# Conditioned convolution block, then a routed mixture-of-experts layer with final normalization

A Trainium2 kernel in Tile, and a series of changes to it. Each change is traced through the code, then its result is given.

The kernel first runs a conditioned convolution block over 2048 tokens in four chunks of 512, then routes each token to experts and normalizes the result. Routing writes an entry table to DRAM, and the expert phase walks a fixed list of steps, each a block of table rows for one expert. For a step, `nc.sync` loads table rows and expert weights, `nc.gpsimd` gathers token rows, the tensor engine transposes and multiplies, and the scalar and vector engines split, scale and activate. Weights arrive in six `raw` tiles over five slots: experts with full blocks are split into `h` and `l`, while small blocks read the raw tiles directly. Tile derives the semaphores from tile accesses, and `issue_after`, priorities and code order shape what each queue issues.

## The inputs

The reference program's inputs, by name, type and shape:

~~~text
x: float32 [1, 2048, 1024]
c: float32 [1, 1024]
ada_w: float32 [1, 1024, 6144]
ada_b: float32 [1, 6144]
norm_mix_g: float32 [1, 1024]
norm_ffn_g: float32 [1, 1024]
final_g: float32 [1024]
conv_w_in: float32 [1, 1024, 2048]
conv_b_in: float32 [1, 2048]
conv_w_dw: float32 [1, 31, 1024]
conv_b_dw: float32 [1, 1024]
conv_ln_g: float32 [1, 1024]
conv_ln_b: float32 [1, 1024]
conv_w_out: float32 [1, 1024, 1024]
hgrn_w_in: float32 [0, 1024, 4096]
hgrn_lb_logits: float32 [1, 1024]
hgrn_norm_g: float32 [0, 1024]
hgrn_w_out: float32 [0, 1024, 1024]
pool_w: float32 [0, 4, 256, 256]
pool_b: float32 [0, 1024]
pool_scale: float32 [0, 1024]
sb_w_qkv: float32 [0, 1024, 3072]
sb_w_out: float32 [0, 1024, 1024]
moe_w_rg: float32 [1, 1024, 4]
moe_b_rg: float32 [1, 4]
moe_w_re: float32 [1, 1024, 32]
moe_b_re: float32 [1, 32]
moe_w_gate: float32 [1, 32, 1024, 512]
moe_w_up: float32 [1, 32, 1024, 512]
moe_w_down: float32 [1, 32, 512, 1024]
~~~

## The kernel

This version passes the check below. Parts that the changes do not touch are left out, as marked.

~~~python
import math
from contextlib import ExitStack
import concourse.bass as bass
import concourse.tile as tile
from concourse import mybir
from concourse._compat import with_exitstack
from concourse.bass import ds
F32 = mybir.dt.float32
F16 = mybir.dt.float16
F32R = mybir.dt.float32r
BF16 = mybir.dt.bfloat16
I32 = mybir.dt.int32
U32 = mybir.dt.uint32
AF = mybir.ActivationFunctionType
OP = mybir.AluOpType
AX = mybir.AxisListType
PSUM = bass.MemoryType.PSUM
DRAM = bass.MemoryType.DRAM
P = 128
T = 2048
D = 1024
KD = D // P
F = 512
KF = F // P
E = 32
OUT_ROWS = T + P
G = 4
EG = 8
NT = T // P
CH = 512
N = [512, 512, 512, 512]
NCH = len(N)
NS = NCH * KD
PIECES = [(c, 0, n) for c, n in enumerate(N)]
PIECES[-1:] = [(len(N) - 1, h * N[-1] // 2, N[-1] // 2) for h in range(2)]
T0 = [sum(N[:c]) for c in range(NCH)]
TPC = [n // P for n in N]
W = 31
HALO = W - 1
EPS = 1e-6
PROFILE = ([(3, 32), (3, 0), (2, 64), (2, 32), (2, 0), (1, 64), (1, 64)] + [(1, 32)] * 6 + [(1, 0)] * 9
           + [(0, 64)] * 8 + [(0, 32)] * 2)
EARLY = 2
EREST = PROFILE[0][1]
NEARLY = EARLY * 128 + EREST
NRB = T // P
NOV = T * 2 // P + E
def order():
    small = [p for p in range(E) if not PROFILE[p][0]]
    large = [p for p in range(E) if PROFILE[p][0] and p != LATE]
    steps, ahead = [], AHEAD
    def add(p, b):
        nonlocal ahead
        steps.append((p, b))
        rows = 128 if b >= 0 else PROFILE[p][1]
        ahead += {128: 17.0, 64: 11.5, 32: 6.5}[rows] - 3.0
    while large or small:
        p = None
        if large and (ahead <= 0 or not small or 0 in large):
            p = large.pop(0 if ahead <= LARGE or 0 in large or len(large) < 2 else -1)
        elif small:
            add(small[0], -1)
            ahead -= 17.5
            small.pop(0)
            continue
        n, r = PROFILE[p]
        for b in ([-1] if r else []) + [*range(n)]:
            if b > 0 and (p or b >= EARLY):
                while small and ahead > 0:
                    add(small.pop(0), -1)
                    ahead -= 17.5
            add(p, b)
        ahead -= 17.5
        if not p:
            ahead = AHEAD
    return steps + [(LATE, b) for b in range(PROFILE[LATE][0])]
LATE = 1
assert PROFILE[LATE][1] == 0
AHEAD, LARGE = 0.0, -5.0
ORDER = order()
RAWB, HLB = 5, 12
FIRSTL = 1
MOE_URGENT = 600
TAPS = [[(0, 18)] * 3 + [(2, 13)] * 5, [(2, 14)] * KD, [(1, 16)] * KD, [(2, 14)] * 5 + [(4, 7)] * 3]
MAXQ = max(q for t in TAPS for q, _ in t)
RW = CH + 4 * (MAXQ - 1)
WPB, WRB, UPB = 8, 1, 4
TMPB = {"nT": 1, "yo": 1, "acc2": 2, "prod": 3}
BANKS = {"po": 1, "pa": 1, "pg": 1, "tr": 2, "lg": 1, "acc": 1, "out": 1}
LAG_DW, LAG_LN, LAG_OUT = 1, 2, 3
DELAY = 2
AFT = (3, 4)
FIRST_AFTER = 2
URGENT = 1500
COLS = {}
_n = 0
for _name, _w in (("c", KD), ("adab", 48), ("gm", KD), ("gf", KD), ("b_in", 16), ("b_dw", KD),
                  ("ln_g", KD), ("ln_b", KD), ("w_dw", KD * W), ("w_pe", KD * 4 * MAXQ), ("w_r", KD * 36), ("prof", 3)):
    COLS[_name] = (_n, _n + _w)
    _n += _w
NCOLS = _n
class Ring:
    def __init__(s, pool, name, n, *a):
        s.pools, s.next = [pool(f"{name}{i}", 1, *a) for i in range(n)], 0
    def tile(s, shape, dt, name):
        s.next += 1
        return s.pools[(s.next - 1) % len(s.pools)].tile(shape, dt, tag="t", name=name)
@with_exitstack
def moe_kernel(ctx, tc, x, cols, ada, fing, w_in, w_out, b_r, wgu, wd, out):
    nc = tc.nc
    V, S, Q = nc.vector, nc.scalar, nc.gpsimd
    const = ctx.enter_context(tc.tile_pool(name="const", bufs=1, reuse_waits="tile"))
    dram = ctx.enter_context(tc.tile_pool(name="dram", bufs=1, space=DRAM))
    x2acc = dram.tile([T + P, D], F32, name="x2acc")
    x1n_d = dram.tile([T, D], F32, name="x1n_d")
    wi_d = dram.tile([2, KD, 2, P, 4 * 256], F32, name="wi_d")
    wo_d = dram.tile([2, KD, P, D], F32, name="wo_d")
    g2_d = dram.tile([1, D], F32, name="g2_d")
    u_d = dram.tile([KD, P, HALO + T], F32, name="u_d")
    tab_d = dram.tile([E * P * NRB, 3], I32, name="tab_d")
    ov_d = dram.tile([NOV, 3], I32, name="ov_d")
    tabv = tab_d[:].rearrange("(e o b) c -> e o b c", o=P, b=NRB)
    p1 = ExitStack()
    def ct(shape, dt=F32, name=None):
        return const.tile(shape, dt, name=name)
    colt = ct([P, NCOLS], name="colt")
    with tc.high_priority(offset=3 * URGENT):
        nc.sync.dma_start(colt[:], cols)
    def col(name):
        a, b = COLS[name]
        return colt[:, a:b]
    ident = ct([P, P], name="ident")
    ones_f = ct([E, P], name="ones_f")
    prof = col("prof")[:E, :]
    upper = ct([P, P], BF16, name="upper")
    ones_bf = ct([P, P], BF16, name="ones_bf")
    sel = ct([P, 1], name="sel")
    iota_row = ct([P, P], name="iota_row")
    eps_t = ct([P, 1], name="eps_t")
    mhalf = ct([P, 8], name="mhalf")
    pcol = ct([P, 1], name="pcol")
    V.memset(eps_t[:], EPS)
    V.memset(mhalf[:], -0.5)
    V.memset(ones_bf[:], 1.0)
    Q.iota(iota_row[:], pattern=[[1, P]], base=0, channel_multiplier=0,
           allow_small_or_imprecise_dtypes=True)
    Q.iota(pcol[:], pattern=[[0, 1]], base=0, channel_multiplier=1,
           allow_small_or_imprecise_dtypes=True)
    V.tensor_scalar(ident[:], iota_row[:], pcol[:], None, op0=OP.is_equal)
    V.tensor_scalar(upper[:], iota_row[:], pcol[:], None, op0=OP.is_gt)
    V.memset(ones_f[:], 1.0)
    pint = ct([P, 1], I32, name="pint")
    V.tensor_copy(pint[:], pcol[:])
    pgrp = {}
    for m in (2, 4):
        pi = ct([P, 1], I32, name=f"pi{m}")
        pgrp[m] = ct([P, 1], name=f"pgrp{m}")
        V.tensor_scalar(pi[:], pint[:], (P // m).bit_length() - 1, None, op0=OP.arith_shift_right)
        V.tensor_copy(pgrp[m][:], pi[:])
    V.memset(sel[:], 0.0)
    for g in range(4):
        V.memset(sel[32 * g:32 * g + 1, :], 1.0)
    modc = ct([P, 48], name="modc")
    A1 = ct([P, KD], name="A1")
    A2 = ct([P, KD], name="A2")
    bh = ct([P, 16], name="bh")
    V.tensor_scalar(bh[:], col("b_in"), 0.5, None, op0=OP.mult)
    ca = ct([P, KD], name="ca")
    S.activation(ca[:], col("c"), AF.Silu)
    cst = ct([P, 36], name="cst")
    Cpre = ct([P, E], BF16, name="Cpre")
    V.memset(Cpre[:], 0.0)
    e0 = ct([P, 2], name="e0")
    oh0 = ct([P, E], name="oh0")
    E0 = ct([1, 1], I32, name="E0")
    desc = ct([P, EG], name="desc")
    V.tensor_scalar(desc[:], iota_row[:, :EG], -1.0, float(EG), op0=OP.mult, op1=OP.add)
    def pool(name, bufs=1, stack=None, **kw):
        return (stack or p1).enter_context(tc.tile_pool(name=name, bufs=bufs, reuse_waits="tile", **kw))
    c1 = pool("c1")
    wdp = pool("wdp")
    c2 = pool("c2")
    sm = pool("sm", 2)
    grp = [pool("grp1")]
    sp = {tag: pool("sp_" + tag, n) for tag, n in TMPB.items()}
# ... lines 186 to 199 left out
    wr2 = c1.tile([P, KD, 64], F32, name="wr2")
    two = c1.tile([P, 36], F32, name="two")
    V.tensor_tensor(two[:], ident[:, :36], ident[:, 64:100], op=OP.add)
    halo = c0.tile([P, KD, HALO], F32, name="halo")
    V.memset(halo[:], 0.0)
    ent = c2.tile([P, NT, 2, 3], I32, name="ent")
    Q.iota(ent[:].rearrange("p i q c -> p i (q c)"), pattern=[[P, NT], [0, 6]], base=0, channel_multiplier=1)
    ini = c0.tile([P, NRB, 3], I32, name="ini")
    V.memset(ini[:].bitcast(F32), 0.0)
    Q.iota(ini[:, :, 1], pattern=[[0, NRB]], base=T, channel_multiplier=1)
    ebase = c2.tile([P, E], F32, name="ebase")
    V.tensor_scalar(ebase[:], iota_row[:, :E], float(P * NRB), None, op0=OP.mult)
    euler = c2.tile([P, 4 * (G + 1)], F32, name="euler")
    V.memset(euler[:], math.e)
    def urgent(offset=URGENT):
        return tc.high_priority(offset=offset)
    def group(name, slot):
        return grp[slot].tile([P, 4, D], F32, tag="grp", name=name)
    def bank(tag, name):
        return ps[tag].tile([P, 512], F32, tag=tag, name=name)
    def tmp(tag, name, shape=(P, 512), dt=F32):
        return sp[tag].tile(list(shape), dt, tag=tag, name=name)
    def raw(name, early):
        pool, tag = (zp, "zz") if early else (wr, name)
        return pool.tile([P, D], F32, tag=tag, name=name)
    def rsqrt(dst, src, n, scale, tag="ms"):
        m = sm.tile([P, 4], F32, tag=tag, name="ms")
        V.tensor_scalar(m[:, :n], src, scale, EPS, op0=OP.mult, op1=OP.add)
        Q.tensor_tensor(dst, m[:, :n], mhalf[:, :n], op=OP.pow)
    ca32 = c0.tile([P, KD, 32], F32, name="ca32")
    V.tensor_copy(ca32[:], ca[:, :, None].to_broadcast([P, KD, 32]))
    def mod_block(b, early, banks=("out", "out")):
        with urgent():
            if banks[0] == "po":
                r = wp.tile([P, D], F32, tag="w", name="adar")
            else:
                r = raw("adar", early)
            nc.sync.dma_start(r[:], ada[b])
            pb = bank(banks[0], "modps")
            for k in range(KD):
                q = k % 4
                nc.tensor.matmul(pb[32 * q:32 * q + 32, :P], ca32[:, k, :], r[:, k * P:(k + 1) * P],
                                 start=(k < 4), stop=(k >= 4), tile_position=(0, 32 * q))
            m = r[:, :P]
            S.activation(m, pb[:, :P], AF.Copy)
            pb2 = bank(banks[1], "modc_ps")
            nc.tensor.matmul(pb2[:, 0:1], m, sel[:], start=True, stop=True)
            V.tensor_tensor(modc[:, b:b + 1], pb2[:, 0:1], col("adab")[:, b:b + 1], op=OP.add)
    hT = {}
    def prep_load(c):
        xs = group("xs", c == 1)
        t0 = T0[c] // P
        if c == 1:
            with tc.issue_after(u_stores[2].ins):
                nc.sync.dma_start(xs[:, :TPC[c], :], x[T0[c]:T0[c] + N[c], :].rearrange("(i p) d -> p i d", p=P))
        elif c == 0:
            for i in range(TPC[c]):
                nc.sync.dma_start(xs[:, i, :], x[(t0 + i) * P:(t0 + i + 1) * P, :])
        else:
            nc.sync.dma_start(xs[:, :TPC[c], :], x[T0[c]:T0[c] + N[c], :].rearrange("(i p) d -> p i d", p=P))
        return xs
    def prep_norm(c, xs):
        with urgent():
            ss = sm.tile([P, 4], F32, tag="ss", name="ss")
            rs = sm.tile([P, 4], F32, tag="rs", name="rs")
            for i in range(TPC[c]):
                junk = tmp("nT", "junk", (P, D), BF16)
                S.activation(junk[:], xs[:, i, :], AF.Square, accum_out=ss[:, i:i + 1])
            rsqrt(rs[:, :TPC[c]], ss[:, :TPC[c]], TPC[c], 1.0 / D)
            for i in range(TPC[c]):
                S.activation(xs[:, i, :], xs[:, i, :], AF.Copy, scale=rs[:, i:i + 1])
    def parts(a):
        return a.rearrange("p (i q) -> p i q", q=P)
    def split(v, h, l):
        S.activation(h, v, AF.Copy)
        V.tensor_tensor(l, v, h.bitcast(F32), op=OP.subtract)
    def prep_tr(c, xs, k):
        with urgent():
            n = N[c]
            pb = bank("tr", "xT")
            for i in range(TPC[c]):
                nc.tensor.transpose(pb[:, i * P:(i + 1) * P], xs[:, i, k * P:(k + 1) * P], ident[:])
            h = hp[f"hh{k}"].tile([P, CH], F32R, name="hh", tag="h")
            l = hp[f"hl{k}"].tile([P, CH], F32R, name="hl", tag="h")
            v = xs[:, :TPC[c], k * P:(k + 1) * P]
            S.activation(v, parts(pb[:, :n]), AF.Identity, bias=modc[:, k:k + 1], scale=A1[:, k:k + 1])
            split(v, parts(h[:, :n]), parts(l[:, :n]))
            hT[k] = (h, l)
    def w_unit(c, src, dst, priority=1500):
        with urgent(priority):
            h = wp.tile([P, D], F32R, tag="w", name="wh")
            l = wp.tile([P, D], F32R, tag="w", name="wl")
# ... lines 292 to 301 left out
            return h, l
    def gemm(po, w, xx, n):
        for k in range(KD):
            xh, xl = xx[k]
            wh, wl = (w[m][:, k * P:(k + 1) * P] if len(w) == 2 else w[2 * m + k // 4][:, k % 4 * P:(k % 4 + 1) * P]
                      for m in range(2))
            nc.tensor.matmul(po[:, :n], wh, xh[:, :n], start=(k == 0), stop=False)
            nc.tensor.matmul(po[:, :n], wh, xl[:, :n], start=False, stop=False)
            nc.tensor.matmul(po[:, :n], wl, xh[:, :n], start=False, stop=(k == KD - 1))
    def w_last(j):
        if j < KD // 2:
            return w_unit(NCH - 1, None, (wo_d[0, j], wo_d[1, j]), 1)
        w = []
        for m, tag in enumerate(("hh", "hl")):
            for h in range(2):
                t = hp[f"{tag}{2 * j + h - KD}"].tile([P, CH], F32R, name="wlast", tag="h")
                nc.sync.dma_start(t[:].bitcast(F32), wo_d[m, j][:, h * 512:(h + 1) * 512])
                w.append(t)
        return w
    u_stores = {}
    def conv_in(c, j):
        n = N[c]
        u = up.tile([P, HALO + CH], F32, tag="u", name="u")
# ... lines 325 to 339 left out
    d32 = sm.tile([P, 32], F32, tag="d32", name="d32", bufs=1)
# ... lines 341 to 346 left out
    def pe_taps(c, j, acc):
# ... lines 348 to 350 left out
        if c * KD + j == NS - 1:
            last = group("R", 0)[:].rearrange("p i d -> p (i d)")
            R = last[:, 4 * (D - RW):].rearrange("p (g w) -> p g w", g=4)
            Wd = last[:, 4 * (D - RW) - 128 * MAXQ:4 * (D - RW)].rearrange("p (q c) -> p q c", c=32)
        else:
            R = rp.tile([P, 4, RW], F32, tag="R", name="R")
            Wd = wdp.tile(shw, F32, tag="Wd", name="Wd")
# ... lines 358 to 368 left out
    def dw(c, j, u):
        n = N[c]
        wdw = col("w_dw")[:, j * W:(j + 1) * W]
        acc = None
        if TAPS[c][j][0]:
            acc = bank("pg" if c * KD + j == NS - 1 else "acc", "acc")
            pe_taps(c, j, acc)
        t0 = 4 * TAPS[c][j][0]
        t1 = t0 + TAPS[c][j][1]
        acc2 = tmp("acc2", "acc2")
        first = None
        for m, k in enumerate(range(t1, W)):
            pr = tmp("prod", "prod")
            S.activation(pr[:, :n], u[:, k:k + n], AF.Copy, scale=wdw[:, k:k + 1])
            if m == 0:
                first = pr
            elif m == 1:
                Q.tensor_tensor(acc2[:, :n], first[:, :n], pr[:, :n], op=OP.add)
            else:
                Q.tensor_tensor(acc2[:, :n], acc2[:, :n], pr[:, :n], op=OP.add)
        y = yp.tile([P, 512], F32, tag="y", name="y")
        with urgent(URGENT // 2):
            k = t0
            if acc is None:
                V.tensor_scalar(y[:, :n], u[:, k:k + n], wdw[:, k:k + 1], None, op0=OP.mult)
            else:
                V.scalar_tensor_tensor(y[:, :n], u[:, k:k + n], wdw[:, k:k + 1], acc[:, :n], op0=OP.mult, op1=OP.add)
        for k in range(t0 + 1, t1):
            V.scalar_tensor_tensor(y[:, :n], u[:, k:k + n], wdw[:, k:k + 1], y[:, :n], op0=OP.mult, op1=OP.add)
        V.scalar_tensor_tensor(y[:, :n], y[:, :n], col("b_dw")[:, j:j + 1], acc2[:, :n], op0=OP.add, op1=OP.add)
        return y
    def shared(c, kind, make):
        if (c, kind) not in kept:
            kept[c, kind] = make()
        return kept[c, kind]
    kept = {}
    def layer_norm(c, o, n, ys):
        with urgent():
            i0, ni = o // P, n // P
            mv = sm.tile([P, 4, 2], F32, tag="mv", name="mv")
            t = shared(c, "t", lambda: group("t", 0))
            for i in range(i0, i0 + ni):
                st = sm.tile([P, 2, 6], F32, tag="st", name="st")
# ... lines 412 to 420 left out
                rstd = sm.tile([P, 1], F32, tag="rstd", name="rstd")
                nmr = sm.tile([P, 1], F32, tag="nmr", name="nmr")
# ... lines 423 to 426 left out
            for k in range(KD):
# ... lines 428 to 430 left out
                zz = shared(c, f"z{k}", lambda: zp.tile([P, 2, CH], F32R, tag="zz", name="zz"))
# ... lines 432 to 436 left out
    def conv_out_load(c, o, n):
        if (c, o, n) == PIECES[-2]:
            xr = xq.tile([P, n // P, D], F32, name="xr")[:]
        else:
            xr = group("xr", 1)[:, :n // P, :]
        for i in range(n // P):
            nc.sync.dma_start(xr[:, i, :], x[T0[c] + o + i * P:T0[c] + o + (i + 1) * P, :])
        return xr, bank("lg" if o == 0 else "acc", "lg")
    def conv_out(c, o, n, j, z, xr, lg):
        end = c == NCH - 1
        w = wlast[j] if end else w_unit(c, w_out[j], (wo_d[0, j], wo_d[1, j]))
# ... lines 448 to 465 left out
    def finish(c, o, n, xr, lg):
# ... lines 467 to 469 left out
        ss = sm.tile([P, 4], F32, tag="ss", name="ss2")
        rs = sm.tile([P, 4], F32, tag="rs", name="rs2")
# ... lines 472 to 478 left out
        L = sm.tile([P, 4, 36], F32, tag="L", name="L")
# ... lines 480 to 488 left out
    def router_bank(c, o):
        return "acc" if c == NCH - 2 else "tr" if (c, o) == PIECES[-2][:2] else "out"
    def first_max(dst, src, mx, n, w):
        shp = [P, n, w]
        V.tensor_tensor(dst, src, mx[:, :, None].to_broadcast(shp), op=OP.is_equal)
        V.tensor_tensor(dst, dst, desc[:, None, EG - w:].to_broadcast(shp), op=OP.mult)
        m = sm.tile([P, 4], F32, tag="fm", name="fm")
        V.tensor_reduce(m[:, :n], dst, axis=AX.X, op=OP.max)
        V.tensor_tensor(dst, dst, m[:, :n, None].to_broadcast(shp), op=OP.is_equal)
    def routing(c, o, nt, L):
        n = nt // P
        L = L[:, :n, :]
        def st(shape, name, dt=F32):
            return rt4.tile(shape, dt, name=name, tag=name) if n == 4 else sm.tile(shape, dt, tag=name + "2", name=name, bufs=1)
# ... lines 503 to 518 left out
        M = st([P, 2, n, E], "M", BF16)
# ... lines 520 to 526 left out
    def routing_end(c, o, n, L, st, vals, M, Ms):
# ... lines 528 to 530 left out
        for i in range(n):
            sl = slice(i * E, (i + 1) * E)
            nc.tensor.matmul(pk[:, sl], upper[:], Ms[:, i, :], start=True, stop=False)
            cp = sm.tile([P, E], BF16, tag="cp", name="cp")
# ... lines 535 to 562 left out
        for i in range(n):
            for q in range(2):
# ... lines 565 to 567 left out
                for w in writes:
                    if end:
                        tc.add_manual_dep(d, w.name, sync, reason="all of the table's entries")
                    else:
                        tc.declare_no_dep(d, w.name, reason="other places of the table")
                if writes and not end:
                    tc.add_manual_dep(d, table_end[0].name, sync, reason="the table as it was")
# ... lines 575 to 577 left out
    def first_expert():
        with urgent():
            pc = bank("acc", "pcs")
            nc.tensor.matmul(pc[:, :E], ones_bf[:], Cpre[:], start=True, stop=True)
            k = sm.tile([P, 2, E], F32, tag="fk", name="fk", bufs=1)
# ... lines 583 to 588 left out
    def first_rows():
        with urgent():
            pc = bank("acc", "pcs")
            nc.tensor.matmul(pc[:, :E], ones_bf[:], Cpre[:], start=True, stop=True)
            k = sm.tile([P, 2, E], F32, tag="fk", name="fk", bufs=1)
            V.tensor_tensor(k[:, 0], oh0[:], pc[:, :E], op=OP.mult)
            V.tensor_reduce(e0[:, 0:1], k[:, 0], axis=AX.X, op=OP.add)
            d = sm.tile([P, 1 + EARLY], F32, tag="fd", name="fd", bufs=1)
# ... lines 597 to 601 left out
            ft = ep.tile([P, EARLY, 3], I32, name="fte")
            nc.sync.dma_start(ft[:], tabv[ds(e, 1), :, 0:EARLY, :].rearrange("e o b c -> (e o) b c"))
            rt = ep.tile([P, 3], I32, name="rte")
            small_rows(rt, e, EARLY, EREST)
            for b in range(-1, EARLY):
                m = P // EREST if b < 0 else 1
                t = rt if b < 0 else ft[:, b, :]
                xg = ep.tile([P, D // m], F32, name=f"xge{b + 1}")
# ... lines 610 to 615 left out
    sync = mybir.DependencyInfo(mybir.DependencyClass.Sync, mybir.DependencyReason.DATA)
    def small_rows(rt, e, b, rest):
        m = P // rest
        for g in range(m):
            nc.sync.dma_start(rt[g * rest:(g + 1) * rest, :], tabv[ds(e, 1), 0:rest, b, :].rearrange("e o c -> (e o) c"))
        V.tensor_scalar(rt[:, 0:2], rt[:, 0:2], float(m), pgrp[m][:], op0=OP.mult, op1=OP.add)
    wrv = col("w_r").rearrange("p (k n) -> p k n", k=KD)
    def mod_A2():
        V.scalar_tensor_tensor(A2[:], modc[:, 32:40], 1.0, col("gf"), op0=OP.add, op1=OP.mult)
        V.memset(wr2[:], 0.0)
        V.tensor_tensor(wr2[:, :, :36], wrv, A2[:, :, None].to_broadcast([P, KD, 36]), op=OP.mult)
    def mod_end():
        pc = bank("out", "pc")
        row = sm.tile([1, 2, 36], F32, tag="brt", name="brt", bufs=1)
        nc.sync.dma_start(row[:, 0], b_r)
        for k in range(KD):
            nc.tensor.matmul(pc[:1, :36], modc[:, 24 + k:25 + k], wrv[:, k, :], start=(k == 0), stop=(k == KD - 1))
        V.tensor_tensor(row[:, 1], pc[:1, :36], row[:, 0], op=OP.add)
        pc = bank("out", "pcb")
        nc.tensor.matmul(pc[:, :36], ones_f[0:1, :], row[:, 1], start=True, stop=True)
        V.tensor_copy(cst[:], pc[:, :36])
    def mod_g2():
        pb = bank("out", "g2t")
        nc.tensor.transpose(pb[:KD, :P], modc[:, 40:48], ident[:])
        g2 = sm.tile([KD, P], F32, tag="g2r", name="g2r", bufs=1)
        V.tensor_copy(g2[:], pb[:KD, :P])
        nc.scalar.dma_start(g2_d[:].rearrange("o (k p) -> (o k) p", p=P), g2[:])
        zt = tmp("yo", "zt")
        V.memset(zt[:], 0.0)
        for h in range(2):
            nc.scalar.dma_start(x2acc[T:T + P, h * 512:(h + 1) * 512], zt[:])
            nc.scalar.dma_start(out[T:T + P, h * 512:(h + 1) * 512], zt[:])
    with urgent(2 * URGENT):
        xs = prep_load(0)
    prep_norm(0, xs)
    for k in range(KD):
        mod_block(8 + k, True, ("lg", "out"))
        mod_block(k, True, ("po", "acc"))
        V.scalar_tensor_tensor(A1[:, k:k + 1], modc[:, 8 + k:9 + k], 1.0, col("gm")[:, k:k + 1],
                               op0=OP.add, op1=OP.mult)
        prep_tr(0, xs, k)
    mods = list(range(16, 24)) + list(range(32, 40)) + list(range(24, 32)) + list(range(40, 48))
    us, ys, zs, outs, ends = {}, {}, {}, {}, []
    done = 0
    def begin(piece):
        c, o, n = piece
        zs[piece] = layer_norm(c, o, n, [ys[c * KD + k] for k in range(KD)])
        outs[piece] = conv_out_load(c, o, n)
    def part(piece, j):
        conv_out(*piece, j, zs[piece], *outs[piece])
        if j == KD - 1:
            return routing(*piece, finish(*piece, *outs[piece]))
    for s in range(NS + LAG_OUT):
        c, j = divmod(s, KD)
        if s < NS:
            us[s] = conv_in(c, j)
            if c + 1 < NCH:
                if j == 4:
                    xs = prep_load(c + 1)
                    if c == 0:
                        with tc.issue_after(u_stores[4].ins):
                            table_end[0] = nc.sync.dma_start(tab_d[:].rearrange("(e o b) c -> o e (b c)", o=P, b=NRB),
                                              ini[:].rearrange("p b c -> p (b c)")[:, None, :].to_broadcast([P, E, NRB * 3])).ins
                if j == 5:
                    prep_norm(c + 1, xs)
                if j == KD - 1:
                    for k in range(KD):
                        prep_tr(c + 1, xs, k)
        for t in (range(s - LAG_DW, s - LAG_DW + 1) if s < NS else range(max(s - LAG_DW, 0), NS) if s == NS else ()):
            if 0 <= t < NS:
                ys[t] = dw(t // KD, t % KD, us[t])
        cl, jl = divmod(s - LAG_LN, KD)
        if 1 <= cl < NCH and jl == 0:
            begin(PIECES[cl - 1])
        co, jo = divmod(s - LAG_OUT, KD)
        if 1 <= co < NCH:
            ends.append((s + DELAY, part(PIECES[co - 1], jo)))
        while ends and (ends[0][0] <= s or s == NS + LAG_OUT - 1):
            f = ends.pop(0)[1]
            if f:
# ... lines 696 to 710 left out
    ep = ctx.enter_context(tc.tile_pool(name="ep", bufs=1, side="right", reuse_waits="tile"))
# ... lines 712 to 714 left out
    g2t = {m: ep.tile([P, D // m], F32, name=f"g2t{m}") for m in (1, 2, 4)}
# ... lines 716 to 730 left out
    tb = p2.enter_context(tc.tile_pool(name="tb", bufs=1, reuse_waits="tile"))
    def tt(shape, name, dt=F32):
        return tb.tile(shape, dt, name=name)
    used = [0]
    def pst(shape, name):
        used[0] += shape[1]
        return spare[:shape[0], used[0] - shape[1]:used[0]]
    io = iota_row[:E, :E]
    with tc.high_priority(offset=URGENT):
# ... lines 740 to 755 left out
        PM = tt([E, E], "PM")
# ... lines 757 to 792 left out
    pv = pst([1, 3 * NOV + 1], "pov")
    nc.tensor.matmul(pv, ones_f[:, 0:1], ov[:], start=True, stop=True)
    ovi = tt([1, 3 * NOV], "ovi", I32)
    V.tensor_copy(ovi[:], pv[:, :3 * NOV])
    V.tensor_copy(n_ovt[:], pv[:, 3 * NOV:])
    Q.dma_start(ov_d[:].rearrange("(o n) c -> o c n", o=1), ovi[:].rearrange("p (c n) -> p c n", c=3),
                allow_slow_non_contiguous=True)
    p2.close()
    last_bank.close()
    p3 = ExitStack()
    xg = Ring(pool, "xg", 3, p3)
    xg.next = 1
    xr = pool("xr", 1, p3)
    xp = pool("xp", 2, p3)
    xt = pool("xt", 2, p3)
    rw = pool("rw", RAWB, p3)
    hl = [pool(f"wx{n}", 1, p3) for n in range(HLB)]
    ps_g = p3.enter_context(tc.tile_pool(name="ps_g", bufs=3, space=PSUM, reuse_waits="tile"))
    ps_x = p3.enter_context(tc.tile_pool(name="ps_x", bufs=3, space=PSUM, reuse_waits="tile"))
    ps_d = p3.enter_context(tc.tile_pool(name="ps_d", bufs=2, space=PSUM, reuse_waits="tile"))
    es, tix = {0: first}, {}
    loads = []
    def number(p):
        if p not in es:
            with tc.issue_after(loads[-1].ins):
                es[p] = nc.sync.value_load(Ei[0:1, p:p + 1], min_val=0, max_val=E - 1)
        return es[p]
    def load_table(p):
        nf, rest = PROFILE[p]
        ft = rt = None
        if nf:
            ft = xr.tile([P, 4, 3], I32, tag="ft", name="ft", bufs=4)
            if p:
                nc.sync.dma_start(ft[:, :nf, :], tabv[ds(number(p), 1), :, 0:nf, :].rearrange("e o b c -> (e o) b c"))
            else:
                for b in range(EARLY, nf):
                    for o, c, n in ((0, b, EREST), (P - EREST, b + 1, 0)):
                        nc.sync.dma_start(ft[o:o + (P - EREST if n else EREST), b, :],
                                          tabv[ds(number(p), 1), n:(P if n else EREST), c, :].rearrange("e o c -> (e o) c"))
        if p and rest:
            rt = xr.tile([P, 3], I32, tag="rt", name="rt", bufs=4)
            small_rows(rt, number(p), nf, rest)
        tix[p] = ft, rt
    def load_expert(p, tiles=range(6)):
        e = number(p)
        raws, parts = ws.setdefault(p, ([], []))
        for n in tiles:
            src, o = (wgu, n * 2048) if n < 4 else (wd, (n - 4) * 2048)
            r = rw.tile([P, 2048], F32, tag="raw", name="wraw")
            with tc.high_priority(offset=0 if len(ws) > 1 else 3 * URGENT):
                loads.append(nc.sync.dma_start(r[:], src[ds(e, 1), :, o:o + 2048].rearrange("o p n -> (o p) n")))
            raws.append((r,))
            if p is not None and PROFILE[p][0]:
                h = hl[2 * n].tile([P, 2048], F32R, tag="hl", name="wh")
                l = hl[2 * n + 1].tile([P, 2048], F32R, tag="hl", name="wl")
                for q in range(2):
                    o = slice(q * 1024, (q + 1) * 1024)
                    S.activation(h[:, o], r[:, o], AF.Copy)
                    (Q if len(ws) == 1 and n % 3 == 2 else V).tensor_tensor(l[:, o], r[:, o], h[:, o].bitcast(F32), op=OP.subtract)
                parts.append((h, l))
    class Step:
        def __init__(s, p, b, m, split=None):
            s.p, s.b, s.m, s.split = p, b, m, m == 1 if split is None else split
            s.w = P // m
            s.n = D // m
        def entry(s, t):
            s.gi, s.si, s.gate = (t[:, q:q + 1].bitcast(F32 if q == 2 else U32) for q in range(3))
        def gather(s):
            if s.p == 0 and s.b in early:
                t, s.xg = early[s.b]
                s.entry(t)
                return
            if s.p not in tix:
                load_table(s.p)
            ft, rt = tix[s.p]
            t = ft[:, s.b, :] if s.split else rt
            s.entry(t)
            s.fetch()
        def fetch(s):
            s.xg = xg.tile([P, D], F32, name="xg")
            Q.indirect_dma_start(out=s.xg[:, :s.n], out_offset=None, in_=x1n_d[:].rearrange("t (m n) -> (t m) n", m=s.m),
                                 in_offset=bass.IndirectOffsetOnAxis(ap=s.gi, axis=0))
        def x_tr(s):
            m, nk = s.m, KD // s.m
            s.xh = xt.tile([P, KD, P], F32R if s.split else F32, tag="xh", name="xh")
            if s.split:
                s.xl = xt.tile([P, KD, P], F32R, tag="xl", name="xl")
            for k0 in range(0, nk, 4):
                nq = min(4, nk)
                ps = ps_x.tile([P, 4, P], F32, tag="x", name="psx")
                for q in range(nq):
                    nc.tensor.transpose(ps[:, q, :], s.xg[:, (k0 + q) * P:(k0 + q + 1) * P], ident[:])
                sl = slice(k0, k0 + nq)
                if m == 1:
                    for q in range(nq):
                        k = k0 + q
                        S.activation(ps[:, q, :], ps[:, q, :], AF.Identity, bias=modc[:, 24 + k:25 + k],
                                     scale=A2[:, k:k + 1])
                else:
                    v = ps[:, :nq, :].rearrange("p q (g t) -> p q g t", g=m)
                    shp = [P, nq, m, s.w]
                    def pk(a):
                        return a.rearrange("p (g q) -> p q g", g=m)[:, :, :, None].to_broadcast(shp)
                    V.tensor_tensor(v, v, pk(A2[:]), op=OP.mult)
                    dst = s.xh[:, sl, :].rearrange("p q (g t) -> p q g t", g=m)
                    V.tensor_tensor(dst, v, pk(modc[:, 24:32]), op=OP.add)
                if m == 1:
                    S.activation(s.xh[:, sl, :], ps[:, :nq, :], AF.Copy)
                if s.split:
                    V.tensor_tensor(s.xl[:, sl, :], ps[:, :nq, :], s.xh[:, sl, :].bitcast(F32), op=OP.subtract)
        def products(s, outs, parts, ws, k, nk, first, last):
            m, w, n = s.m, s.w, s.n
            per = nk // m
# ... lines 906 to 918 left out
        def gate_up(s, ks):
            if 0 in ks:
                s.pg = [ps_g.tile([P, 512], F32, tag="g", name="pg") for _ in range(2 if s.m == 1 else 1)]
            parts = (s.xh, s.xl) if s.split else (s.xh,)
            for k in ks:
                s.products(s.pg, parts, ws[s.p][s.split][k // 2], k, KD, k == 0, k == KD - 1)
        def act(s):
            s.hid = xp.tile([P, F], F32, tag="sg", name="sg")
            w = min(2, 4 // s.m)
            for i, ps in enumerate(s.pg):
                v = ps[:, :w * 256].rearrange("p (q a n) -> p q a n", a=2, n=P)
                o = s.hid[:, i * 256:i * 256 + w * P].rearrange("p (q n) -> p q n", n=P)
                S.activation(o, v[:, :, 0, :], AF.Silu)
                V.scalar_tensor_tensor(o, v[:, :, 1, :], s.gate, o, op0=OP.mult, op1=OP.mult)
        def hid_tr(s):
            nk = KF // s.m
            ps = ps_x.tile([P, KF, P], F32, tag="x", name="psh")
            for q in range(nk):
                nc.tensor.transpose(ps[:, q, :], s.hid[:, q * P:(q + 1) * P], ident[:])
            s.hh = xp.tile([P, KF, P], F32R if s.split else F32, tag="hh", name="hidh")
            S.activation(s.hh[:, :nk, :], ps[:, :nk, :], AF.Copy)
            if s.split:
                s.hlo = xp.tile([P, KF, P], F32R, tag="hlo", name="hidl")
                V.tensor_tensor(s.hlo[:, :nk, :], ps[:, :nk, :], s.hh[:, :nk, :].bitcast(F32), op=OP.subtract)
        def down(s):
            ys = xp.tile([P, D], F32, tag="ys", name="ys")
            n = min(512, s.n)
            outs = [ps_d.tile([P, 512], F32, tag="d", name="pd") for _ in range(2 if s.m == 1 else 1)]
# ... lines 947 to 958 left out
        def norm(s):
            xa = xg.tile([P, D], F32, name="xa")
            at = bass.IndirectOffsetOnAxis(ap=s.si, axis=0)
            Q.indirect_dma_start(out=xa[:], out_offset=None, in_=x2acc[:, :], in_offset=at)
            V.tensor_tensor(s.ys[:], s.ys[:], xa[:], op=OP.add)
            final(xa[:], s.ys[:])
            Q.indirect_dma_start(out=out[:, :], out_offset=at, in_=xa[:], in_offset=None)
    steps = []
    for p, b in ORDER:
        steps.append(Step(p, b, 1 if b >= 0 else P // PROFILE[p][1]))
    ws = {}
    def start(s):
        if s.p not in ws:
            load_expert(s.p)
        with tc.high_priority(offset=MOE_URGENT):
            s.x_tr()
    def ahead(n):
        if n < len(steps):
            with tc.high_priority(offset=MOE_URGENT):
                steps[n].gather()
    def further_blocks():
        n_ov = nc.values_load(n_ovt[0:1, 0:1], min_val=0, max_val=NOV)
        with tc.For_i(0, n_ov, 1) as i:
            et = xr.tile([1, 3], I32, tag="et", name="et", bufs=1)
            nc.sync.dma_start(et[:], ov_d[ds(i, 1), :])
            thr = xr.tile([P, 1], I32, tag="thr", name="thr", bufs=1)
            nc.sync.dma_start(thr[:], ov_d[ds(i, 1), 2:3].to_broadcast([P, 1]))
            e = nc.sync.value_load(et[0:1, 0:1], min_val=0, max_val=E - 1)
            eb = nc.sync.value_load(et[0:1, 1:2], min_val=0, max_val=NRB - 1)
            ix = xr.tile([P, 3], I32, tag="ix", name="ix", bufs=1)
            nc.sync.dma_start(ix[:], tabv[ds(e, 1), :, ds(eb, 1), :].rearrange("e o b c -> (e o) (b c)"))
            on = xr.tile([P, 3], F32, tag="on", name="on", bufs=1)
            V.tensor_scalar(on[:, 2:3], pcol[:], float(T), None, op0=OP.add)
            V.tensor_copy(on[:, 0:1], thr[:])
            V.tensor_tensor(on[:, 0:1], pcol[:], on[:, 0:1], op=OP.is_ge)
            V.tensor_copy(on[:, 1:2], ix[:, 1:2])
            V.tensor_scalar(on[:, 1:2], on[:, 1:2], on[:, 2:3], on[:, 0:1], op0=OP.subtract, op1=OP.mult)
            V.tensor_tensor(on[:, 1:2], on[:, 1:2], on[:, 2:3], op=OP.add)
            V.tensor_copy(ix[:, 1:2], on[:, 1:2])
            V.tensor_tensor(ix[:, 2:3].bitcast(F32), ix[:, 2:3].bitcast(F32), on[:, 0:1], op=OP.mult)
            es[None] = e
            s = Step(None, 0, 1, False)
            s.entry(ix)
            s.fetch()
            s.x_tr()
            load_expert(None)
            s.gate_up(range(KD))
            s.act()
            s.hid_tr()
            s.down()
    def final(dst, src):
        ss = xr.tile([P, 1], F32, tag="ss", name="ss", bufs=4)
        S.activation(dst, src, AF.Square, accum_out=ss[:])
        V.tensor_scalar(ss[:], ss[:], 1.0 / D, EPS, op0=OP.mult, op1=OP.add)
        Q.tensor_tensor(ss[:], ss[:], mhalf[:, 0:1], op=OP.pow)
        V.scalar_tensor_tensor(dst, src, ss[:], fg[:], op0=OP.mult, op1=OP.mult)
    def final_norm():
        for i in range(NT):
            t = rw.tile([P, 2048], F32, tag="raw", name="ft")
            nc.sync.dma_start(t[:, :D], x2acc[i * P:(i + 1) * P, :])
            final(t[:, D:], t[:, :D])
            nc.scalar.dma_start(out[i * P:(i + 1) * P, :], t[:, D:])
    new = next(n for n, s in enumerate(steps) if s.p)
    ahead(0)
    ahead(1)
    start(steps[0])
    late = []
    for n in range(len(steps) + 1):
        s = steps[n] if n < len(steps) else None
        t = steps[n - 1] if n > 0 else None
        after = {AFT[0]: counts, AFT[1]: sorted_}
        if s:
            with tc.issue_after(after[2 * n].ins) if 2 * n in after else ExitStack():
                s.gate_up(range(0, 4))
        if t:
            with tc.high_priority(offset=MOE_URGENT):
                t.hid_tr()
        if s:
            with tc.issue_after(after[2 * n + 1].ins) if 2 * n + 1 in after else ExitStack():
                s.gate_up(range(4, 8))
            with tc.high_priority(offset=MOE_URGENT):
                s.act()
            if n + 1 == new:
                load_expert(steps[new].p, range(FIRSTL))
                ahead(new)
                load_expert(steps[new].p, range(FIRSTL, 6))
            if n + 2 != new:
                ahead(n + 2)
            if n + 1 < len(steps):
                start(steps[n + 1])
        if t:
            t.down()
            if t.p == LATE:
                late.append(t)
        if n == 8:
            fg = early[0][1]
            nc.sync.dma_start(fg[:], fing.to_broadcast([P, D]))
        if s and s.p == LATE and s.b == 0:
            further_blocks()
            final_norm()
        for q in late[:-1] if n < len(steps) else list(late):
            q.norm()
            late.remove(q)
    p3.close()
def host_layout(inputs):
    import numpy as np
    f = lambda n: np.asarray(inputs[n])
    c = np.ascontiguousarray
    def colv(v):
        return v.reshape(-1, P).T
    x = f("x").reshape(T, D)
    w_dw = f("conv_w_dw")[0].reshape(W, KD, P).transpose(2, 1, 0).reshape(P, KD * W)
    w_pe = f("conv_w_dw")[0][:4 * MAXQ].reshape(MAXQ, 4, KD, 4, 32).transpose(1, 4, 2, 3, 0).reshape(P, KD * 4 * MAXQ)
    w_r = np.concatenate([f("moe_w_rg")[0], f("moe_w_re")[0]], axis=1)
    w_r = w_r.reshape(KD, P, 36).transpose(1, 0, 2).reshape(P, KD * 36)
    prof = np.zeros((P, 3), np.float32)
    for p, (n, r) in enumerate(PROFILE):
        prof[p] = (n, n * P + r, r)
    cols = np.concatenate([
        colv(f("c")[0]), colv(f("ada_b")[0]), colv(f("norm_mix_g")[0]), colv(f("norm_ffn_g")[0]),
        colv(f("conv_b_in")[0]), colv(f("conv_b_dw")[0]), colv(f("conv_ln_g")[0]), colv(f("conv_ln_b")[0]),
        w_dw, w_pe, w_r, prof], axis=1)
    return {
        "x": c(x),
        "cols": c(cols),
        "ada": c(f("ada_w")[0].reshape(KD, P, 48, P).transpose(2, 1, 0, 3).reshape(48, P, KD * P)),
        "fing": c(f("final_g").reshape(1, D)),
        "w_in": c(f("conv_w_in")[0].reshape(KD, P, 2, KD, P).transpose(3, 2, 1, 0, 4).reshape(KD, 2, P, KD * P)),
        "w_out": c(f("conv_w_out")[0].reshape(KD, P, KD, P).transpose(2, 1, 0, 3).reshape(KD, P, KD * P)),
        "b_r": c(np.concatenate([f("moe_b_rg")[0], f("moe_b_re")[0]]).reshape(1, 36)),
        "wgu": c(np.stack([f("moe_w_gate")[0].reshape(E, KD, P, KF, P), f("moe_w_up")[0].reshape(E, KD, P, KF, P)], axis=4)
                 .transpose(0, 2, 1, 3, 4, 5).reshape(E, P, KD * 2 * F)),
        "wd": c(f("moe_w_down")[0].reshape(E, KF, P, D).transpose(0, 2, 1, 3).reshape(E, P, KF * D)),
    }
_INS = ["x", "cols", "ada", "fing", "w_in", "w_out", "b_r", "wgu", "wd"]
def kernel(**inputs):
    import numpy as np
    import concourse.bacc as bacc
    from concourse.bass_utils import run_bass_kernel_spmd
    nc = bacc.Bacc("TRN2", target_bir_lowering=False, num_devices=1)
    host = host_layout(inputs)
    arrays, args = {}, []
    for name in _INS:
        a = host[name]
        arrays[f"in_{name}"] = a
        args.append(nc.dram_tensor(f"in_{name}", a.shape, mybir.dt.from_np(a.dtype), kind="ExternalInput").ap())
    out = nc.dram_tensor("out_0", (OUT_ROWS, D), F32, kind="ExternalOutput").ap()
    with tile.TileContext(nc, schedule_with_timeline_sim=True) as tc:
        moe_kernel(tc, *args, out)
    r = run_bass_kernel_spmd(nc, [arrays], core_ids=[0])
    return np.asarray(r.results[0]["out_0"])[:T].reshape(1, T, D)
~~~

## The check

Each version is built for the chip and then run in the instruction-level simulator with its race detector on. The run must end, and the outputs must be finite and agree with the reference within bounds. A version can fail by a data race (a PSUM bank conflict among them), a semaphore race, a deadlock, NaN or inf, wrong values, a read of memory that it has not written, or a refusal by the build. The simulator fills memory that was never written with NaN and refuses most reads of bytes that still belong to an earlier tile. Tile gives a tile its slot at its first write; tiles of one tag take their slots in the order in which the code first writes them, while other ready work may be reordered; a deadlock over slots is found when the kernel is built.

## Change 1, to the kernel above

~~~diff
--- before.py
+++ after.py
@@ -79,7 +79,7 @@
 AHEAD, LARGE = 0.0, -5.0
 ORDER = order()
 RAWB, HLB = 5, 12
-FIRSTL = 1
+FIRSTL = 8
 MOE_URGENT = 600
 TAPS = [[(0, 18)] * 3 + [(2, 13)] * 5, [(2, 14)] * KD, [(1, 16)] * KD, [(2, 14)] * 5 + [(4, 7)] * 3]
 MAXQ = max(q for t in TAPS for q, _ in t)
@@ -848,8 +848,9 @@
                 for q in range(2):
                     o = slice(q * 1024, (q + 1) * 1024)
                     S.activation(h[:, o], r[:, o], AF.Copy)
-                    (Q if len(ws) == 1 and n % 3 == 2 else V).tensor_tensor(l[:, o], r[:, o], h[:, o].bitcast(F32), op=OP.subtract)
+                    (Q if not ws and n % 3 == 2 else V).tensor_tensor(l[:, o], r[:, o], h[:, o].bitcast(F32), op=OP.subtract)
                 parts.append((h, l))
+        return raws, parts
     class Step:
         def __init__(s, p, b, m, split=None):
             s.p, s.b, s.m, s.split = p, b, m, m == 1 if split is None else split
@@ -969,11 +970,13 @@
     ws = {}
     def start(s):
         if s.p not in ws:
-            load_expert(s.p)
+            ws[s.p] = load_expert(s.p)
         with tc.high_priority(offset=MOE_URGENT):
             s.x_tr()
     def ahead(n):
         if n < len(steps):
+            if len(ws) == 1 and steps[n].p not in ws:
+                ws[steps[n].p] = load_expert(steps[n].p)
             with tc.high_priority(offset=MOE_URGENT):
                 steps[n].gather()
     def further_blocks():
@@ -1001,7 +1004,7 @@
             s.entry(ix)
             s.fetch()
             s.x_tr()
-            load_expert(None)
+            ws[None] = load_expert(None)
             s.gate_up(range(KD))
             s.act()
             s.hid_tr()
@@ -1018,7 +1021,6 @@
             nc.sync.dma_start(t[:, :D], x2acc[i * P:(i + 1) * P, :])
             final(t[:, D:], t[:, :D])
             nc.scalar.dma_start(out[i * P:(i + 1) * P, :], t[:, D:])
-    new = next(n for n, s in enumerate(steps) if s.p)
     ahead(0)
     ahead(1)
     start(steps[0])
@@ -1038,12 +1040,7 @@
                 s.gate_up(range(4, 8))
             with tc.high_priority(offset=MOE_URGENT):
                 s.act()
-            if n + 1 == new:
-                load_expert(steps[new].p, range(FIRSTL))
-                ahead(new)
-                load_expert(steps[new].p, range(FIRSTL, 6))
-            if n + 2 != new:
-                ahead(n + 2)
+            ahead(n + 2)
             if n + 1 < len(steps):
                 start(steps[n + 1])
         if t:
~~~

The change loads the first new expert whole inside `ahead`, before that step's `gather`, stores what `load_expert` returns in `ws`, and tests `not ws` for the subtract's engine. Two things are to be checked: whether the sixth `raw` tile of that expert gets one of five slots without blocking the `small_rows` DMAs its step needs, and whether `ws` at each test and store leads every step to its own expert's tiles.

`order()` gives expert 0 the entries `steps[0]` to `steps[2]` and expert 22 `steps[3]`. At n = 1 `ahead(3)` finds `len(ws) == 1`, so six `raw` loads of expert 22 are written on `nc.sync` before `gather` writes its two `small_rows` DMAs there. `PROFILE[22]` is (0, 64), so no `h` and `l` exist and the matmuls read the raw tiles. After expert 0 returns its slots, loads 0 to 4 fill all five. Load 5 waits for tile 0, held until `gate_up` of step 3 reads it; that needs `s.xh`, which needs `s.xg`, which needs `rt` from `small_rows`.

`MOE_URGENT` is a preference and no edge puts `small_rows` before load 5. The Trainium skill's DMA page places a DMA's semaphore wait on the issuing sequencer, and here load 5 likely holds the `small_rows` DMAs written behind it. The circle closes with five slots held.

As for `ws`, `setdefault` inserts the key first and later stores keep the same lists, so `not ws` is false and `V` subtracts. That place holds, but the slots never free.

Verdict: it deadlocks.

Result: the version deadlocked.

~~~text
DeadlockException: Deadlock detected!
Tile wraw_8988 (needed by I-8989, InstDMACopy from kernel.py::843) is waiting for a slot of tag 'raw' of pool 'rw' (bufs=5); all of that tag's slots are held by wraw_8978, wraw_8980, wraw_8982, wraw_8984, wraw_8986.
If the tiles on a line above must be live at the same time, raise bufs= for their tag or give some of them another tag.
  line 1103, in kernel: with tile.TileContext(nc, schedule_with_timeline_sim=True) as tc:
~~~

## Change 2, to the kernel above

~~~diff
--- before.py
+++ after.py
@@ -79,7 +79,7 @@
 AHEAD, LARGE = 0.0, -5.0
 ORDER = order()
 RAWB, HLB = 5, 12
-FIRSTL = 1
+FIRSTL = 8
 MOE_URGENT = 600
 TAPS = [[(0, 18)] * 3 + [(2, 13)] * 5, [(2, 14)] * KD, [(1, 16)] * KD, [(2, 14)] * 5 + [(4, 7)] * 3]
 MAXQ = max(q for t in TAPS for q, _ in t)
@@ -831,15 +831,16 @@
                                           tabv[ds(number(p), 1), n:(P if n else EREST), c, :].rearrange("e o c -> (e o) c"))
         if p and rest:
             rt = xr.tile([P, 3], I32, tag="rt", name="rt", bufs=4)
-            small_rows(rt, number(p), nf, rest)
+            with tc.issue_after(loads[FIRSTL if len(ws) == 2 else 0].ins):
+                small_rows(rt, number(p), nf, rest)
         tix[p] = ft, rt
-    def load_expert(p, tiles=range(6)):
+    def load_expert(p):
         e = number(p)
-        raws, parts = ws.setdefault(p, ([], []))
-        for n in tiles:
+        raws, parts = [], []
+        for n in range(6):
             src, o = (wgu, n * 2048) if n < 4 else (wd, (n - 4) * 2048)
             r = rw.tile([P, 2048], F32, tag="raw", name="wraw")
-            with tc.high_priority(offset=0 if len(ws) > 1 else 3 * URGENT):
+            with tc.high_priority(offset=0 if ws else 3 * URGENT):
                 loads.append(nc.sync.dma_start(r[:], src[ds(e, 1), :, o:o + 2048].rearrange("o p n -> (o p) n")))
             raws.append((r,))
             if p is not None and PROFILE[p][0]:
@@ -848,8 +849,9 @@
                 for q in range(2):
                     o = slice(q * 1024, (q + 1) * 1024)
                     S.activation(h[:, o], r[:, o], AF.Copy)
-                    (Q if len(ws) == 1 and n % 3 == 2 else V).tensor_tensor(l[:, o], r[:, o], h[:, o].bitcast(F32), op=OP.subtract)
+                    (Q if not ws and n % 3 == 2 else V).tensor_tensor(l[:, o], r[:, o], h[:, o].bitcast(F32), op=OP.subtract)
                 parts.append((h, l))
+        return raws, parts
     class Step:
         def __init__(s, p, b, m, split=None):
             s.p, s.b, s.m, s.split = p, b, m, m == 1 if split is None else split
@@ -969,11 +971,13 @@
     ws = {}
     def start(s):
         if s.p not in ws:
-            load_expert(s.p)
+            ws[s.p] = load_expert(s.p)
         with tc.high_priority(offset=MOE_URGENT):
             s.x_tr()
     def ahead(n):
         if n < len(steps):
+            if len(ws) == 1 and steps[n].p not in ws:
+                ws[steps[n].p] = load_expert(steps[n].p)
             with tc.high_priority(offset=MOE_URGENT):
                 steps[n].gather()
     def further_blocks():
@@ -1001,7 +1005,7 @@
             s.entry(ix)
             s.fetch()
             s.x_tr()
-            load_expert(None)
+            ws[None] = load_expert(None)
             s.gate_up(range(KD))
             s.act()
             s.hid_tr()
@@ -1018,7 +1022,6 @@
             nc.sync.dma_start(t[:, :D], x2acc[i * P:(i + 1) * P, :])
             final(t[:, D:], t[:, :D])
             nc.scalar.dma_start(out[i * P:(i + 1) * P, :], t[:, D:])
-    new = next(n for n, s in enumerate(steps) if s.p)
     ahead(0)
     ahead(1)
     start(steps[0])
@@ -1038,12 +1041,7 @@
                 s.gate_up(range(4, 8))
             with tc.high_priority(offset=MOE_URGENT):
                 s.act()
-            if n + 1 == new:
-                load_expert(steps[new].p, range(FIRSTL))
-                ahead(new)
-                load_expert(steps[new].p, range(FIRSTL, 6))
-            if n + 2 != new:
-                ahead(n + 2)
+            ahead(n + 2)
             if n + 1 < len(steps):
                 start(steps[n + 1])
         if t:
~~~

The change loads the first new expert whole inside `ahead`, fills `ws` only after `load_expert` returns, and orders `load_table`'s `small_rows` behind an entry of `loads`. Two things are to be checked: whether those `small_rows` DMAs can issue before any `raw` load whose slot waits for the step they feed, and whether `loads[FIRSTL if len(ws) == 2 else 0]` exists at every call of `load_table`.

At n = 1 `ahead(3)` sees `ws` holding only expert 0 and calls `load_expert(22)`, which appends `loads[6]` to `loads[11]` on `nc.sync`. Only then does `gather` reach `small_rows`, whose `issue_after` names `loads[8]`, the third of these loads. That edge is a lower bound: nothing holds `loads[11]` back until the table rows are fetched, and code order has it in front.

Expert 22 has profile (0, 64), so its raw tiles feed the matmuls. `loads[6]` to `loads[10]` fill the five `raw` slots. `loads[11]` needs tile 0, released by `gate_up` of step 3. That step needs `x_tr`, then the gathered `xg`, then `rt`, then the two `small_rows` DMAs, written and likely held behind `loads[11]`. Tiles 1 to 3 wait for the same `gate_up`, tile 4 for the `down` after it, so no slot returns and the circle is closed.

The index itself is safe. `loads` has twelve entries when `len(ws)` is first 2, so `loads[8]` exists, and `loads[0]` exists after `start(steps[0])`. The kernel still cannot be scheduled.

Verdict: it deadlocks.

Result: the version deadlocked.

~~~text
DeadlockException: Deadlock detected!
Tile wraw_8988 (needed by I-8989, InstDMACopy from kernel.py::844) is waiting for a slot of tag 'raw' of pool 'rw' (bufs=5); all of that tag's slots are held by wraw_8978, wraw_8980, wraw_8982, wraw_8984, wraw_8986.
If the tiles on a line above must be live at the same time, raise bufs= for their tag or give some of them another tag.
  line 1104, in kernel: with tile.TileContext(nc, schedule_with_timeline_sim=True) as tc:
~~~

## Change 3, to the kernel above

~~~diff
--- before.py
+++ after.py
@@ -79,7 +79,6 @@
 AHEAD, LARGE = 0.0, -5.0
 ORDER = order()
 RAWB, HLB = 5, 12
-FIRSTL = 1
 MOE_URGENT = 600
 TAPS = [[(0, 18)] * 3 + [(2, 13)] * 5, [(2, 14)] * KD, [(1, 16)] * KD, [(2, 14)] * 5 + [(4, 7)] * 3]
 MAXQ = max(q for t in TAPS for q, _ in t)
@@ -90,6 +89,7 @@
 LAG_DW, LAG_LN, LAG_OUT = 1, 2, 3
 DELAY = 2
 AFT = (3, 4)
+LASTDW = 0
 FIRST_AFTER = 2
 URGENT = 1500
 COLS = {}
@@ -683,7 +683,8 @@
                         prep_tr(c + 1, xs, k)
         for t in (range(s - LAG_DW, s - LAG_DW + 1) if s < NS else range(max(s - LAG_DW, 0), NS) if s == NS else ()):
             if 0 <= t < NS:
-                ys[t] = dw(t // KD, t % KD, us[t])
+                with urgent() if t >= NS - LASTDW else ExitStack():
+                    ys[t] = dw(t // KD, t % KD, us[t])
         cl, jl = divmod(s - LAG_LN, KD)
         if 1 <= cl < NCH and jl == 0:
             begin(PIECES[cl - 1])
@@ -805,42 +806,38 @@
     xr = pool("xr", 1, p3)
     xp = pool("xp", 2, p3)
     xt = pool("xt", 2, p3)
-    rw = pool("rw", RAWB, p3)
+    rwp = pool("rw", RAWB, p3); rw = type("X", (), {"tile": lambda s, sh, dt, name: rwp.tile(sh, dt, tag="raw", name=name)})()
     hl = [pool(f"wx{n}", 1, p3) for n in range(HLB)]
     ps_g = p3.enter_context(tc.tile_pool(name="ps_g", bufs=3, space=PSUM, reuse_waits="tile"))
     ps_x = p3.enter_context(tc.tile_pool(name="ps_x", bufs=3, space=PSUM, reuse_waits="tile"))
     ps_d = p3.enter_context(tc.tile_pool(name="ps_d", bufs=2, space=PSUM, reuse_waits="tile"))
     es, tix = {0: first}, {}
-    loads = []
-    def number(p):
+    def load_table(p):
         if p not in es:
-            with tc.issue_after(loads[-1].ins):
-                es[p] = nc.sync.value_load(Ei[0:1, p:p + 1], min_val=0, max_val=E - 1)
-        return es[p]
-    def load_table(p):
+            es[p] = nc.sync.value_load(Ei[0:1, p:p + 1], min_val=0, max_val=E - 1)
         nf, rest = PROFILE[p]
         ft = rt = None
         if nf:
             ft = xr.tile([P, 4, 3], I32, tag="ft", name="ft", bufs=4)
             if p:
-                nc.sync.dma_start(ft[:, :nf, :], tabv[ds(number(p), 1), :, 0:nf, :].rearrange("e o b c -> (e o) b c"))
+                nc.sync.dma_start(ft[:, :nf, :], tabv[ds(es[p], 1), :, 0:nf, :].rearrange("e o b c -> (e o) b c"))
             else:
                 for b in range(EARLY, nf):
                     for o, c, n in ((0, b, EREST), (P - EREST, b + 1, 0)):
                         nc.sync.dma_start(ft[o:o + (P - EREST if n else EREST), b, :],
-                                          tabv[ds(number(p), 1), n:(P if n else EREST), c, :].rearrange("e o c -> (e o) c"))
+                                          tabv[ds(es[p], 1), n:(P if n else EREST), c, :].rearrange("e o c -> (e o) c"))
         if p and rest:
             rt = xr.tile([P, 3], I32, tag="rt", name="rt", bufs=4)
-            small_rows(rt, number(p), nf, rest)
+            small_rows(rt, es[p], nf, rest)
         tix[p] = ft, rt
-    def load_expert(p, tiles=range(6)):
-        e = number(p)
-        raws, parts = ws.setdefault(p, ([], []))
-        for n in tiles:
+    def load_expert(p):
+        e = es[p]
+        raws, parts = [], []
+        for n in range(6):
             src, o = (wgu, n * 2048) if n < 4 else (wd, (n - 4) * 2048)
-            r = rw.tile([P, 2048], F32, tag="raw", name="wraw")
-            with tc.high_priority(offset=0 if len(ws) > 1 else 3 * URGENT):
-                loads.append(nc.sync.dma_start(r[:], src[ds(e, 1), :, o:o + 2048].rearrange("o p n -> (o p) n")))
+            r = rw.tile([P, 2048], F32, name="wraw")
+            with tc.high_priority(offset=0 if ws else 3 * URGENT):
+                nc.sync.dma_start(r[:], src[ds(e, 1), :, o:o + 2048].rearrange("o p n -> (o p) n"))
             raws.append((r,))
             if p is not None and PROFILE[p][0]:
                 h = hl[2 * n].tile([P, 2048], F32R, tag="hl", name="wh")
@@ -848,8 +845,9 @@
                 for q in range(2):
                     o = slice(q * 1024, (q + 1) * 1024)
                     S.activation(h[:, o], r[:, o], AF.Copy)
-                    (Q if len(ws) == 1 and n % 3 == 2 else V).tensor_tensor(l[:, o], r[:, o], h[:, o].bitcast(F32), op=OP.subtract)
+                    (Q if not ws and n % 3 == 2 else V).tensor_tensor(l[:, o], r[:, o], h[:, o].bitcast(F32), op=OP.subtract)
                 parts.append((h, l))
+        return raws, parts
     class Step:
         def __init__(s, p, b, m, split=None):
             s.p, s.b, s.m, s.split = p, b, m, m == 1 if split is None else split
@@ -969,7 +967,7 @@
     ws = {}
     def start(s):
         if s.p not in ws:
-            load_expert(s.p)
+            ws[s.p] = load_expert(s.p)
         with tc.high_priority(offset=MOE_URGENT):
             s.x_tr()
     def ahead(n):
@@ -1001,7 +999,7 @@
             s.entry(ix)
             s.fetch()
             s.x_tr()
-            load_expert(None)
+            ws[None] = load_expert(None)
             s.gate_up(range(KD))
             s.act()
             s.hid_tr()
@@ -1014,11 +1012,10 @@
         V.scalar_tensor_tensor(dst, src, ss[:], fg[:], op0=OP.mult, op1=OP.mult)
     def final_norm():
         for i in range(NT):
-            t = rw.tile([P, 2048], F32, tag="raw", name="ft")
+            t = rw.tile([P, 2048], F32, name="ft")
             nc.sync.dma_start(t[:, :D], x2acc[i * P:(i + 1) * P, :])
             final(t[:, D:], t[:, :D])
             nc.scalar.dma_start(out[i * P:(i + 1) * P, :], t[:, D:])
-    new = next(n for n, s in enumerate(steps) if s.p)
     ahead(0)
     ahead(1)
     start(steps[0])
@@ -1038,12 +1035,7 @@
                 s.gate_up(range(4, 8))
             with tc.high_priority(offset=MOE_URGENT):
                 s.act()
-            if n + 1 == new:
-                load_expert(steps[new].p, range(FIRSTL))
-                ahead(new)
-                load_expert(steps[new].p, range(FIRSTL, 6))
-            if n + 2 != new:
-                ahead(n + 2)
+            ahead(n + 2)
             if n + 1 < len(steps):
                 start(steps[n + 1])
         if t:
~~~

The change drops `number`, `loads` and the split first load, reads expert numbers in `load_table` without `issue_after`, wraps the `rw` pool, and adds a `LASTDW` guard around `dw`. Two things are to be checked: whether the unordered `value_load`s, table DMAs and six `raw` loads over five slots can always proceed on the sync queue, and whether `es[p]` is set before every `load_expert(p)`.

Iteration n calls `ahead(n + 2)` before `start(steps[n + 1])`. `steps[0]` to `steps[2]` belong to expert 0 and `steps[3]` to expert 22, whose `value_load` and two `small_rows` DMAs are written at n = 1 and whose six `raw` loads at n = 2. The table DMAs also carry `MOE_URGENT` against offset 0. The sixth load waits for tile 0, freed by `gate_up` of step 3; the `rt` behind that step's `xg` and `xh` is fetched by sync work already in front. The first five loads wait for tiles of earlier steps and splits. A `value_load` takes no `raw` slot. The wrapper passes `tag="raw"` for `wraw` and `ft`, so one set of five slots remains, and the queue proceeds.

`es` starts as `{0: first}`. For any other expert, `load_table` sets `es[p]` inside `gather`, one iteration before `start` calls `load_expert(p)`. `further_blocks` writes `es[None] = e` ahead of `load_expert(None)`. With `LASTDW = 0` the guard asks `t >= 32` while t ends at 31, so `dw` keeps its priority.

Verdict: it passes the check.

Result: the version passed the check.

## Change 4, on top of change 3

This one passes the check and is taken as given; later changes start from it.

~~~diff
--- before.py
+++ after.py
@@ -683,8 +683,7 @@
                         prep_tr(c + 1, xs, k)
         for t in (range(s - LAG_DW, s - LAG_DW + 1) if s < NS else range(max(s - LAG_DW, 0), NS) if s == NS else ()):
             if 0 <= t < NS:
-                with urgent() if t >= NS - LASTDW else ExitStack():
-                    ys[t] = dw(t // KD, t % KD, us[t])
+                ys[t] = dw(t // KD, t % KD, us[t])
         cl, jl = divmod(s - LAG_LN, KD)
         if 1 <= cl < NCH and jl == 0:
             begin(PIECES[cl - 1])
~~~

## Change 5, on top of change 4

~~~diff
--- before.py
+++ after.py
@@ -89,7 +89,6 @@
 LAG_DW, LAG_LN, LAG_OUT = 1, 2, 3
 DELAY = 2
 AFT = (3, 4)
-LASTDW = 0
 FIRST_AFTER = 2
 URGENT = 1500
 COLS = {}
@@ -805,38 +804,42 @@
     xr = pool("xr", 1, p3)
     xp = pool("xp", 2, p3)
     xt = pool("xt", 2, p3)
-    rwp = pool("rw", RAWB, p3); rw = type("X", (), {"tile": lambda s, sh, dt, name: rwp.tile(sh, dt, tag="raw", name=name)})()
+    rw = pool("rw", RAWB, p3)
     hl = [pool(f"wx{n}", 1, p3) for n in range(HLB)]
     ps_g = p3.enter_context(tc.tile_pool(name="ps_g", bufs=3, space=PSUM, reuse_waits="tile"))
     ps_x = p3.enter_context(tc.tile_pool(name="ps_x", bufs=3, space=PSUM, reuse_waits="tile"))
     ps_d = p3.enter_context(tc.tile_pool(name="ps_d", bufs=2, space=PSUM, reuse_waits="tile"))
     es, tix = {0: first}, {}
+    loads = []
+    def number(p):
+        if p not in es:
+            with tc.issue_after(loads[-1].ins):
+                es[p] = nc.sync.value_load(Ei[0:1, p:p + 1], min_val=0, max_val=E - 1)
+        return es[p]
     def load_table(p):
-        if p not in es:
-            es[p] = nc.sync.value_load(Ei[0:1, p:p + 1], min_val=0, max_val=E - 1)
         nf, rest = PROFILE[p]
         ft = rt = None
         if nf:
             ft = xr.tile([P, 4, 3], I32, tag="ft", name="ft", bufs=4)
             if p:
-                nc.sync.dma_start(ft[:, :nf, :], tabv[ds(es[p], 1), :, 0:nf, :].rearrange("e o b c -> (e o) b c"))
+                nc.sync.dma_start(ft[:, :nf, :], tabv[ds(number(p), 1), :, 0:nf, :].rearrange("e o b c -> (e o) b c"))
             else:
                 for b in range(EARLY, nf):
                     for o, c, n in ((0, b, EREST), (P - EREST, b + 1, 0)):
                         nc.sync.dma_start(ft[o:o + (P - EREST if n else EREST), b, :],
-                                          tabv[ds(es[p], 1), n:(P if n else EREST), c, :].rearrange("e o c -> (e o) c"))
+                                          tabv[ds(number(p), 1), n:(P if n else EREST), c, :].rearrange("e o c -> (e o) c"))
         if p and rest:
             rt = xr.tile([P, 3], I32, tag="rt", name="rt", bufs=4)
-            small_rows(rt, es[p], nf, rest)
+            small_rows(rt, number(p), nf, rest)
         tix[p] = ft, rt
     def load_expert(p):
-        e = es[p]
+        e = number(p)
         raws, parts = [], []
         for n in range(6):
             src, o = (wgu, n * 2048) if n < 4 else (wd, (n - 4) * 2048)
-            r = rw.tile([P, 2048], F32, name="wraw")
+            r = rw.tile([P, 2048], F32, tag="raw", name="wraw")
             with tc.high_priority(offset=0 if ws else 3 * URGENT):
-                nc.sync.dma_start(r[:], src[ds(e, 1), :, o:o + 2048].rearrange("o p n -> (o p) n"))
+                loads.append(nc.sync.dma_start(r[:], src[ds(e, 1), :, o:o + 2048].rearrange("o p n -> (o p) n")))
             raws.append((r,))
             if p is not None and PROFILE[p][0]:
                 h = hl[2 * n].tile([P, 2048], F32R, tag="hl", name="wh")
@@ -1011,7 +1014,7 @@
         V.scalar_tensor_tensor(dst, src, ss[:], fg[:], op0=OP.mult, op1=OP.mult)
     def final_norm():
         for i in range(NT):
-            t = rw.tile([P, 2048], F32, name="ft")
+            t = rw.tile([P, 2048], F32, tag="raw", name="ft")
             nc.sync.dma_start(t[:, :D], x2acc[i * P:(i + 1) * P, :])
             final(t[:, D:], t[:, :D])
             nc.scalar.dma_start(out[i * P:(i + 1) * P, :], t[:, D:])
~~~

The change removes `LASTDW` and the `rw` wrapper, and brings back `loads` and `number`, which orders each `value_load` it makes behind the latest weight load. Two things are to be checked: whether the `raw` load at `loads[-1]` can always get its slot without waiting for work that needs the held `value_load`, and whether `loads` is non-empty whenever `number` meets a `p` missing from `es`.

Iteration n runs `ahead(n + 2)` before `start(steps[n + 1])`, so when `number` reads an expert for step n + 2, `loads[-1]` belongs to an expert first used at step n or earlier. At n = 1 and n = 2 that is `loads[5]`, the sixth load of expert 0. Its slot comes from raw tile 0, freed by the split and by step 0, neither of which reads `es[22]` or `es[23]`. At n = 3 `number(24)` stands behind `loads[11]`, the sixth load of expert 22. That load waits for `gate_up` of step 3, whose table rows used the `value_load` written at n = 1. Each edge leads from a load for step n or earlier to a value for step n + 2 and none leads back, so the held `value_load` closes no circle.

The first `p` missing from `es` is 22, at n = 1. `start(steps[0])` has by then appended six loads. Expert 0 is in `es` from the start, `load_expert(p)` follows `load_table(p)`, and `further_blocks` sets `es[None]` first, so `loads[-1]` always exists.

Verdict: it passes the check.

Result: the version passed the check.
